# A change to a kernel

A Trainium2 kernel in Tile for eight cores. Each change is traced through the code before it is run; then its result is given, and at the end why.

## The inputs

From the reference program:

~~~python
D_MODEL = 2048
BATCH = 1
SEQ = 512
DEPTH = 1
GRID_W = 64
MIX_WIDTH = D_MODEL
CONV_WIDTH = MIX_WIDTH // 2
NA_HEADS = 16
NA_HEAD_DIM = (MIX_WIDTH - CONV_WIDTH) // NA_HEADS
NA_WIDTH = NA_HEADS * NA_HEAD_DIM
CONV_KERNEL = 31
WIN_ROWS_MAX = 8
WIN_COLS = 16
D_FF = 4 * D_MODEL
IN_COLS = 2 * CONV_WIDTH + 3 * NA_WIDTH
RMS_EPS = 1e-6
LN_EPS = 1e-5
NEG_INF = -1e30
kernel_name = "hybrid_conv_natten_encoder"
_drawn_inputs = setup_float32
def setup_float32(seed: int = 0) -> dict:
    key = jax.random.key(0)
    ks = jax.random.split(key, 16)
    f32 = jnp.float32
    x = jax.random.normal(ks[0], (BATCH, SEQ, D_MODEL), f32)
    w_in = jax.random.normal(ks[1], (DEPTH, D_MODEL, IN_COLS), f32) * D_MODEL ** -0.5
    w_dw = jax.random.normal(ks[2], (DEPTH, CONV_KERNEL, CONV_WIDTH), f32) * CONV_KERNEL ** -0.5
    b_dw = jax.random.normal(ks[3], (DEPTH, CONV_WIDTH), f32) * 0.01
    conv_ln_g = 1.0 + 0.05 * jax.random.normal(ks[4], (DEPTH, CONV_WIDTH), f32)
    conv_ln_b = 0.01 * jax.random.normal(ks[5], (DEPTH, CONV_WIDTH), f32)
    rpb = 0.02 * jax.random.normal(ks[6], (DEPTH, NA_HEADS, 2 * WIN_ROWS_MAX - 1, 2 * WIN_COLS - 1), f32)
    w_out = jax.random.normal(ks[7], (DEPTH, MIX_WIDTH, D_MODEL), f32) * MIX_WIDTH ** -0.5
    w_up = jax.random.normal(ks[8], (DEPTH, D_MODEL, D_FF), f32) * D_MODEL ** -0.5
    w_down = jax.random.normal(ks[9], (DEPTH, D_FF, D_MODEL), f32) * D_FF ** -0.5
    pre_mix_g = 1.0 + 0.05 * jax.random.normal(ks[10], (DEPTH, D_MODEL), f32)
    post_mix_g = 1.0 + 0.05 * jax.random.normal(ks[11], (DEPTH, D_MODEL), f32)
    pre_mlp_g = 1.0 + 0.05 * jax.random.normal(ks[12], (DEPTH, D_MODEL), f32)
    post_mlp_g = 1.0 + 0.05 * jax.random.normal(ks[13], (DEPTH, D_MODEL), f32)
    return {"x": x, "w_in": w_in, "w_dw": w_dw, "b_dw": b_dw, "conv_ln_g": conv_ln_g,
            "conv_ln_b": conv_ln_b, "rpb": rpb, "w_out": w_out, "w_up": w_up, "w_down": w_down,
            "pre_mix_g": pre_mix_g, "post_mix_g": post_mix_g, "pre_mlp_g": pre_mlp_g,
            "post_mlp_g": post_mlp_g}
def setup_float32(seed=0):
    import zlib
    import numpy as np
    out = dict(_drawn_inputs(seed))
    spreads = {}
    factors = {'b_dw': 4.321, 'conv_ln_b': 7.182, 'rpb': 8.0}
    for name, (base, spread) in spreads.items():
        noise = np.random.default_rng([zlib.crc32(name.encode()), seed]).standard_normal(out[name].shape)
        drawn = base * np.exp(spread * noise) if base else spread * noise
        out[name] = __import__('jax').numpy.asarray(drawn.astype(out[name].dtype))
    for name, factor in factors.items():
        out[name] = (out[name] * factor).astype(out[name].dtype)
    return out
def setup_inputs():
    return {k: jnp.asarray(v).astype(jnp.bfloat16) for k, v in setup_float32(0).items()}
~~~

## The kernel

This version passes the check below.

~~~python
from contextlib import ExitStack
from concourse import mybir
import concourse.bass as bass
from concourse.masks import make_identity
AX = ("core_a", "core_b", "hbm")
BF = mybir.dt.bfloat16
F32 = mybir.dt.float32
ALU = mybir.AluOpType
ACTF = mybir.ActivationFunctionType
AXX = mybir.AxisListType.X
GROUPS = [list(range(8))]
NEG = -1.0e30
def input_shard_spec():
    return {
        "x": (None, AX, None),
        "w_up": (None, None, AX),
        "w_down": (None, AX, None),
        "w_dw": (None, None, AX),
        "b_dw": (None, AX),
        "rpb": (None, AX, None, None),
    }
def kernel(tc, ins, outs):
    nc = tc.nc
    ins = {k: v[:] for k, v in ins.items()}
    out = outs[0]
    x, w_in, w_out = ins["x"][0], ins["w_in"][0], ins["w_out"][0]
    w_up, w_down = ins["w_up"][0], ins["w_down"][0]
    SYNC = mybir.DependencyInfo(mybir.DependencyClass.Sync, mybir.DependencyReason.DATA)
    ET = mybir.EngineType
    with (
        tc.tile_pool(name="sb", bufs=1) as sb,
        tc.tile_pool(name="wk", bufs=2) as wk,
        tc.tile_pool(name="ps", bufs=1, space=bass.MemoryType.PSUM) as ps,
        tc.tile_pool(name="dr", bufs=1, space=bass.MemoryType.DRAM) as dr,
        ExitStack() as stack,
    ):
        stack.enter_context(tc.manual_schedule(engines={ET.PE, ET.DVE, ET.Activation, ET.Pool, ET.SP}))
        hist = []
        def after(inst, *deps):
            for d in deps:
                tc.add_manual_dep(inst.ins, d.ins.name, SYNC, reason="order")
            return inst
        def load(dst, src, depth=4, dep=None):
            d = nc.sync.dma_start(dst, src)
            if len(hist) >= depth:
                after(d, hist[-depth])
            if dep is not None:
                after(d, dep)
            hist.append(d)
            return d
        def bank(i, shape, dt, name):
            return ps.tile(shape, dt, tag=f"b{i}", name=name)
        def bc(ap, shape, axis):
            return ap.unsqueeze(axis).broadcast_to(shape)
        def opened(stream, outs_, n):
            return tc.collective(replica_groups=GROUPS, shared_outs=outs_, sems=n, stream=stream)
        def send(cc, i, dst, src, **kw):
            inc = cc.remote_dma_broadcast_einops(dst, src, remote_sem=cc.sems[i], **kw)
            cc.wait_inc(cc.sems[i], inc, acquire=[dst])
        def gather(dst, src, stream, repeat="R p f -> S p R f", **kw):
            with tc.collective(replica_groups=GROUPS, shared_outs=[dst], sems=1, stream=stream) as cc:
                inc = cc.remote_dma_broadcast_einops(dst, src, remote_sem=cc.sems[0], **(({"repeat": repeat} if repeat else {}) | kw))
                cc.wait_inc(cc.sems[0], inc, acquire=[dst])
        xo = sb.tile([64, 2048], BF, name="xo")
        nc.sync.dma_start(xo[:, 0:1024], x[:, 0:1024])
        pva = sb.tile([16, 128], BF, name="pva")
        nc.scalar.dma_start(xo[:, 1024:2048], x[:, 1024:2048])
        nc.scalar.dma_start(pva[:], ins["pre_mix_g"].rearrange("o (k p) -> (o k) p", p=128))
        pid = nc.sync.partition_id()
        win = sb.tile([128, 16, 5, 128], BF, name="win", tag="B")
        win_v = w_in.rearrange("(k p) (s c) -> p k s c", p=128, s=5)
        def load_win(k0, k1, s, **kw):
            return load(win[:, k0:k1, s, :], win_v[:, k0:k1, s, bass.ds(pid * 128, 128)], **kw)
        wl = [[load_win(4 * p, 4 * p + 4, s, depth=5) for s in (2, 3, 4)] for p in range(4)]
        for s in (1, 0):
            for q in range(4):
                load_win(4 * q, 4 * q + 4, s)
        zpad = sb.tile([1, 16], BF, name="zpad")
        nc.vector.memset(zpad[:], 0.0)
        junk = sb.tile([128, 512], BF, name="junk")
        nc.vector.memset(junk[:], 0.0)
        ident = sb.tile([128, 128], BF, name="ident")
        make_identity(nc, ident[:])
        rpbd = dr.tile([946], BF, name="rpbd")
        nc.scalar.dma_start(rpbd[0:8].unsqueeze(0), zpad[:, 0:8])
        nc.scalar.dma_start(rpbd[938:946].unsqueeze(0), zpad[:, 8:16])
        nc.scalar.dma_start(rpbd[8:938], ins["rpb"].flatten())
        pv = sb.tile([80, 128], BF, name="pv")
        nc.scalar.dma_start(pv[48:79, :], ins["w_dw"][0])
        nc.scalar.dma_start(pv[79:80, :], ins["b_dw"])
        nc.scalar.dma_start(pv[0:16, :], ins["pre_mlp_g"].rearrange("o (k p) -> (o k) p", p=128))
        nc.scalar.dma_start(pv[16:32, :], ins["post_mix_g"].rearrange("o (k p) -> (o k) p", p=128))
        nc.scalar.dma_start(pv[32:40, :], ins["conv_ln_g"].rearrange("o (k p) -> (o k) p", p=128))
        nc.scalar.dma_start(pv[40:48, :], ins["conv_ln_b"].rearrange("o (k p) -> (o k) p", p=128))
        ones_f = sb.tile([128, 128], F32, name="ones_f")
        nc.vector.memset(ones_f[:], 1.0)
        eps6 = sb.tile([128, 1], F32, name="eps6")
        nc.vector.memset(eps6[:], 1e-6)
        onesm = sb.tile([128, 128], BF, name="onesm")
        nc.vector.memset(onesm[:], 1.0 / 1024)
        onesd = sb.tile([128, 128], BF, name="onesd")
        nc.vector.memset(onesd[:], 1.0 / 2048)
        dmy = sb.tile([128, 1], F32, name="dmy")
        nc.scalar.activation(dmy[:], eps6[:], ACTF.Ln)
        nc.scalar.activation(dmy[:], eps6[:], ACTF.Exp)
        warm = bank(7, [128, 512], F32, "warm")
        def warmup(n):
            for _ in range(n):
                nc.tensor.matmul(warm[:], junk[:, 0:128], junk[:], start=True, stop=True)
        warmup(5)
        gpp = bank(6, [128, 16], BF, "gpp")
        nc.tensor.transpose(gpp[:], pva[:], ident[0:16, 0:16])
        g_pre = sb.tile([128, 16], F32, name="g_pre")
        nc.vector.tensor_copy(g_pre[:], gpp[:])
        xop = bank(5, [128, 16, 64], BF, "xop")
        xgo = sb.tile([128, 16, 64], BF, name="xgo")
        xg = [sb.tile([128, 8, 4, 64], BF, name=f"xg{p}", tag=f"C{p}") for p in range(4)]
        rb = sb.tile([128, 512], F32, name="rb", tag="rb")
        rbr = rb[:].rearrange("p (r n) -> p r n", r=8)
        xblk = ExitStack()
        xcc = xblk.enter_context(opened("x", [t_[:] for t_ in xg] + [rbr], 5))
        def send_x(p, *deps):
            sl = slice(4 * p, 4 * p + 4)
            ev = nc.vector.tensor_tensor(out=xgo[:, sl, :], in0=xop[:, sl, :],
                                         in1=bc(g_pre[:, sl], [128, 4, 64], 2), op=ALU.mult)
            after(ev, *deps)
            send(xcc, p, xg[p][:].rearrange("p r k n -> p r (k n)"), xgo[:, sl, :].rearrange("p k n -> p (k n)"),
                 repeat="R p f -> S p R f")
        for p in range(4):
            for m in range(4 * p, 4 * p + 4):
                nc.tensor.transpose(xop[:, m, :], xo[:, 128 * m : 128 * m + 128], ident[0:64, 0:64])
            if p < 2:
                send_x(p)
        warmup(7)
        Lr = sb.tile([128, 2, 249], BF, name="Lr")
        base = rpbd[:]
        flip = sb.tile([128, 128], BF, name="flip")
        nc.gpsimd.memset(flip[:], 0.0)
        nc.gpsimd.affine_select(out=flip[:], in_=flip[:], compare_op=ALU.not_equal, fill=1.0,
                                base=-127, pattern=[[1, 128]], channel_multiplier=1)
        msk = sb.tile([128, 3, 32], F32, name="msk")
        nc.gpsimd.memset(msk[:], 0.0)
        def keep(ap, n, step, base_, mult):
            nc.gpsimd.affine_select(out=ap, in_=ap, compare_op=ALU.is_ge, fill=NEG, base=base_,
                                    pattern=[[step, n]], channel_multiplier=mult)
        keep(msk[:, 0, :], 32, 8, 71, -1)
        keep(msk[:, 0, 16:32], 16, -8, 8 * (7 - 16), 1)
        keep(msk[:, 1, :], 32, 8, 7, -1)
        keep(msk[:, 1, :], 32, -8, 8 * 15, 1)
        keep(msk[:, 2, 0:16], 16, 8, 8 * (-16) + 71, -1)
        keep(msk[:, 2, 16:32], 16, -8, 8 * 7, 1)
        for h in range(2):
            nc.gpsimd.dma_start(
                Lr[:, h, :],
                bass.AP(base.tensor, base.offset + h * 465, [[1, 16], [31, 8], [1, 249]]),
            )
        send_x(2, wl[1][1])
        send_x(3)
        acc = {s: bank(b, [128, 512], F32, f"acc{s}") for s, b in ((2, 2), (3, 3), (4, 4))}
        def proj(s, ks):
            for k in ks:
                nc.tensor.matmul(acc[s][:].rearrange("p (r n) -> p r n", r=8), win[:, k, s, :],
                                 xg[k // 4][:, :, k % 4, :], start=k == 0, stop=k == 15)
        for s in (2, 3, 4):
            proj(s, range(0, 4))
        for s in (2, 3, 4):
            proj(s, range(4, 8))
        ss = sb.tile([64, 4], F32, name="ss")
        sqj = sb.tile([64, 1024], BF, name="sqj", tag="bm0")
        nc.scalar.activation(sqj[:], xo[:, 0:1024], ACTF.Square, accum_out=ss[:, 0:1])
        nc.scalar.activation(sqj[:], xo[:, 1024:2048], ACTF.Square, accum_out=ss[:, 1:2])
        nc.vector.tensor_tensor(out=ss[:, 2:3], in0=ss[:, 0:1], in1=ss[:, 1:2], op=ALU.add)
        rdg = sb.tile([64, 64], F32, name="rdg")
        nc.vector.tensor_scalar(out=rdg[:], in0=ident[0:64, 0:64], scalar1=ss[:, 2:3], scalar2=None, op0=ALU.mult)
        rbp = bank(6, [128, 64], F32, "rbp")
        nc.tensor.matmul(rbp[:], ones_f[0:64, :], rdg[:], start=True, stop=True)
        rbo = sb.tile([128, 64], F32, name="rbo")
        nc.scalar.activation(rbo[:], rbp[:], ACTF.Ln, scale=1.0 / 2048, bias=eps6[:])
        nc.scalar.activation(rbo[:], rbo[:], ACTF.Exp, scale=-0.5)
        send(xcc, 4, rbr, rbo[:], repeat="R p f -> S p R f")
        xblk.close()
        xT = sb.tile([128, 16, 64], BF, name="xT")
        nc.scalar.copy(xT[:], xop[:])
        pvp = bank(7, [128, 80], BF, "pvp")
        nc.tensor.transpose(pvp[:, 0:80], pv[:], ident[0:80, 0:80])
        pvt = sb.tile([128, 80], F32, name="pvt")
        nc.vector.tensor_copy(pvt[:], pvp[:, 0:80])
        g_mlp, g_post = pvt[:, 0:16], pvt[:, 16:32]
        ln_g, ln_b, wdw_t, bdw_t = pvt[:, 32:40], pvt[:, 40:48], pvt[:, 48:79], pvt[:, 79:80]
        Lps = bank(1, [128, 2, 249], F32, "Lps")
        nc.tensor.matmul(Lps[:].rearrange("p a b -> p (a b)"), flip[:], Lr[:].rearrange("p a b -> p (a b)"),
                         start=True, stop=True)
        Lf = sb.tile([128, 2, 264], F32, name="Lf", tag="Lf")
        nc.gpsimd.memset(Lf[:], 0.0)
        nc.vector.tensor_copy(Lf[:, :, 0:249], Lps[:])
        bm = [sb.tile([128, 3, 256], F32, name=f"bm{h}", tag=f"bm{h}") for h in range(2)]
        for h in range(2):
            for kind, shift in ((0, 8), (1, 0), (2, -8)):
                lo = max(0, -shift)
                hi = min(32, 32 - shift)
                dst = bm[h][:, kind, :].rearrange("p (c r) -> p c r", r=8)
                lf = Lf[:, h, 0:248].rearrange("p (r c) -> p c r", c=31)
                n_main = min(hi, 31 - shift)
                nc.gpsimd.tensor_tensor(
                    out=dst[:, lo:n_main, :],
                    in0=lf[:, lo + shift : n_main + shift, :],
                    in1=msk[:, kind, lo:n_main].unsqueeze(2).broadcast_to([128, n_main - lo, 8]),
                    op=ALU.add,
                )
                if n_main < hi:
                    lf1 = Lf[:, h, 1:249].rearrange("p (r c) -> p c r", c=31)
                    nc.gpsimd.tensor_tensor(
                        out=dst[:, n_main:hi, :],
                        in0=lf1[:, n_main + shift - 1 : hi + shift - 1, :],
                        in1=msk[:, kind, n_main:hi].unsqueeze(2).broadcast_to([128, hi - n_main, 8]),
                        op=ALU.add,
                    )
                if lo > 0:
                    nc.gpsimd.memset(dst[:, 0:lo, :], NEG)
                if hi < 32:
                    nc.gpsimd.memset(dst[:, hi:32, :], NEG)
        i32 = sb.tile([128, 32], BF, name="i32")
        nc.vector.tensor_copy(i32[:], ident[:, 0:32])
        for b in range(1, 4):
            nc.vector.tensor_tensor(out=i32[:], in0=i32[:], in1=ident[:, 32 * b : 32 * b + 32], op=ALU.add)
        dg = sb.tile([128, 31, 32], BF, name="dg")
        wdh = sb.tile([128, 31], F32, name="wdh")
        nc.vector.tensor_scalar(out=wdh[:], in0=wdw_t, scalar1=0.5, scalar2=None, op0=ALU.mult)
        nc.gpsimd.tensor_tensor(
            out=dg[:], in0=i32[:].unsqueeze(1).broadcast_to([128, 31, 32]),
            in1=wdh[:].unsqueeze(2).broadcast_to([128, 31, 32]), op=ALU.mult)
        up = sb.tile([128, 544], BF, name="up")
        nc.gpsimd.memset(up[:], 0.0)
        for s in (2, 3, 4):
            proj(s, range(8, 12))
        for s in (2, 3, 4):
            proj(s, range(12, 16))
        qkv = {}
        for s in (2, 3, 4):
            qkv[s] = sb.tile([128, 512], BF, name=f"qkv{s}")
            cr = lambda a: a.rearrange("p (r c) -> p r c", r=8)
            nc.vector.tensor_tensor(out=qkv[s][:].rearrange("p (c r) -> p r c", r=8), in0=cr(acc[s][:]), in1=cr(rb[:]),
                                    op=ALU.mult)
        qT, kT, vT = qkv[2], qkv[3], qkv[4]
        acc[1] = bank(5, [128, 512], F32, "acc1")
        acc[0] = bank(6, [128, 512], F32, "acc0")
        wins = (0, 64, 192, 256)
        kinds = (0, 1, 1, 2)
        vblk = ((0, 1), (4, 5), (5, 6), (2, 3))
        yatt = sb.tile([128, 8, 64], BF, name="yatt")
        sc_banks = ((2, 3), (4, 1))
        pT_banks = (7, 0, 7, 0)
        o_banks = (2, 3)
        pn = {}
        spsd = {}
        sxd = {}
        proj(1, range(0, 10))
        def scores(jp, h):
            sps = bank(sc_banks[jp][h], [128, 2, 256], F32, "sps")
            for jj in range(2):
                j = 2 * jp + jj
                nc.tensor.matmul(sps[:, jj, :], qT[64 * h : 64 * h + 64, 128 * j : 128 * j + 128],
                                 kT[64 * h : 64 * h + 64, wins[j] : wins[j] + 256], start=True, stop=True)
            spsd[jp, h] = sps
        def soft_a(jp, h):
            sps = spsd[jp, h]
            S = wk.tile([128, 2, 256], F32, name="S")
            nmx = wk.tile([128, 2], F32, name="nmx", bufs=4)
            sm = wk.tile([128, 2], F32, name="sm", bufs=4)
            pe = wk.tile([128, 2, 256], BF, name="pe")
            for jj in range(2):
                nc.vector.scalar_tensor_tensor(out=S[:, jj, :], in0=sps[:, jj, :], scalar=0.125,
                                               in1=bm[h][:, kinds[2 * jp + jj], :], op0=ALU.mult, op1=ALU.add)
            nc.vector.tensor_reduce(out=nmx[:], in_=S[:], axis=AXX, op=ALU.max, negate=True)
            for jj in range(2):
                nc.scalar.activation(pe[:, jj, :], S[:, jj, :], ACTF.Exp, bias=nmx[:, jj : jj + 1],
                                     accum_out=sm[:, jj : jj + 1])
            sxd[jp, h] = (pe, sm)
        def soft_b(jp, h):
            pe, sm = sxd[jp, h]
            rs = wk.tile([128, 2], F32, name="rs", bufs=4)
            pnt = wk.tile([128, 2, 256], BF, name="pnt", bufs=4)
            nc.vector.reciprocal(rs[:], sm[:])
            for jj in range(2):
                nc.vector.tensor_scalar(out=pnt[:, jj, :], in0=pe[:, jj, :], scalar1=rs[:, jj : jj + 1],
                                        scalar2=None, op0=ALU.mult)
            pn[jp, h] = pnt
        scores(0, 0)
        scores(0, 1)
        scores(1, 0)
        proj(1, range(10, 16))
        vps = bank(0, [128, 7, 128], BF, "vps")
        for i, st in enumerate((0, 128, 256, 384, 64, 192, 320)):
            nc.tensor.transpose(vps[:, i, :], vT[:, st : st + 128], ident[:])
        scores(1, 1)
        def pv_tile(j):
            jp, jj = j // 2, j % 2
            if jj == 0:
                opsd[jp] = bank(o_banks[jp], [128, 2, 128], F32, "ops")
            ptp = bank(pT_banks[j], [128, 2, 2, 128], BF, "ptp")
            for h in range(2):
                for kb in range(2):
                    nc.tensor.transpose(ptp[:, h, kb, :], pn[jp, h][:, jj, 128 * kb : 128 * kb + 128], ident[:])
            pT = wk.tile([128, 2, 2, 128], BF, name="pT")
            nc.scalar.copy(pT[:], ptp[:])
            return pT
        def pv_mm(j, pT):
            jp, jj = j // 2, j % 2
            ops = opsd[jp]
            for kb in range(2):
                for h in range(2):
                    nc.tensor.matmul(ops[64 * h : 64 * h + 64, jj, :],
                                     vn[:, vblk[j][kb], 64 * h : 64 * h + 64], pT[:, h, kb, :],
                                     start=kb == 0, stop=kb == 1)
        def pv_out(jp):
            nc.vector.tensor_copy(yatt[:, :, 32 * jp : 32 * jp + 32].rearrange("p r c -> p c r"),
                                  opsd[jp][:].rearrange("p j (c r) -> p (j c) r", r=8))
        opsd = {}
        proj(0, range(0, 13))
        soft_a(0, 0)
        soft_a(0, 1)
        vn = sb.tile([128, 7, 128], BF, name="vn")
        nc.scalar.copy(vn[:], vps[:])
        soft_b(0, 0)
        soft_a(1, 0)
        gsc = sb.tile([128, 512], F32, name="gsc", tag="gsc")
        nc.vector.tensor_tensor(out=gsc[:], in0=acc[1][:], in1=rb[:], op=ALU.mult)
        th = sb.tile([128, 512], F32, name="th", tag="th")
        nc.scalar.activation(th[:], gsc[:], ACTF.Tanh, scale=0.5)
        soft_b(0, 1)
        soft_a(1, 1)
        thr = sb.tile([128, 512], F32, name="thr", tag="asc")
        nc.vector.scalar_tensor_tensor(out=thr[:], in0=th[:], scalar=1.0, in1=rb[:], op0=ALU.add, op1=ALU.mult)
        p0 = pv_tile(0)
        p1 = pv_tile(1)
        proj(0, range(13, 16))
        nc.vector.tensor_tensor(out=up[:, 15:527], in0=acc[0][:], in1=thr[:], op=ALU.mult)
        soft_b(1, 0)
        soft_b(1, 1)
        pv_mm(0, p0)
        pv_mm(1, p1)
        pv_out(0)
        cb = [bank(b, [128, 512], F32, f"cb{i}") for i, b in enumerate((5, 6, 4, 1))]
        def conv_taps(rounds):
            for s in rounds:
                for c in range(4):
                    j = 4 * s + c
                    if j >= 31:
                        continue
                    for i in range(4):
                        nc.tensor.matmul(cb[i][32 * c : 32 * c + 32, :], dg[32 * i : 32 * i + 32, j, :],
                                         up[32 * i : 32 * i + 32, j : j + 512], start=s == 0, stop=(j + 4 >= 31),
                                         tile_position=(32 * i, 32 * c))
        conv_taps(range(0, 5))
        p2_ = pv_tile(2)
        p3_ = pv_tile(3)
        conv_taps(range(5, 8))
        pv_mm(2, p2_)
        pv_mm(3, p3_)
        ra = sb.tile([128, 8, 64], BF, name="ra")
        U = sb.tile([128, 2, 8, 64], BF, name="U")
        yblk = ExitStack()
        ycc = yblk.enter_context(opened("y", [ra[:], U[:, 0, :, :]], 2))
        csl = [wk.tile([128, 512], BF, name="cs", bufs=4) for _ in range(4)]
        pv_out(1)
        send(ycc, 0, ra[:], yatt[:], rearrange="R P S F -> S P R F")
        nc.scalar.copy(csl[1][:], cb[1][:])
        nc.vector.tensor_copy(csl[0][:], cb[0][:])
        nc.scalar.copy(csl[3][:], cb[3][:])
        nc.vector.tensor_copy(csl[2][:], cb[2][:])
        cv = bank(0, [128, 512], F32, "cv")
        for i in (1, 0, 3, 2):
            nc.tensor.matmul(cv[32 * i : 32 * i + 32, :], i32[:], csl[i][:], start=True, stop=True)
        yc = sb.tile([128, 8, 64], BF, name="yc")
        nc.vector.tensor_scalar(out=yc[:].rearrange("p s n -> p (s n)"), in0=cv[:], scalar1=bdw_t, scalar2=None, op0=ALU.add)
        send(ycc, 1, U[:, 0, :, :], yc[:], rearrange="R P S F -> S P R F")
        yblk.close()
        hr = [sb.tile([128, 8, 4, 64], BF, name=f"hr{p}", tag=f"C{p}") for p in range(4)]
        hblk = ExitStack()
        hcc = hblk.enter_context(opened("h", [t_[:] for t_ in hr], 4))
        nc.scalar.activation(dmy[:], sxd[1, 1][1][:, 1:2], ACTF.Ln)
        nc.scalar.activation(dmy[:], eps6[:], ACTF.Exp)
        woA = sb.tile([128, 4, 2048], BF, name="woA", tag="A")
        wot = [woA[:, 0:2], woA[:, 2:4]] + [sb.tile([128, 2, 2048], BF, name=f"wo{i}", tag=f"w{i}")[:] for i in range(6)]
        wo_v = w_out.rearrange("(k p) c -> p k c", p=128)
        order = list(range(8, 16)) + [4, 5, 6, 7, 0, 1, 2, 3]
        for k in order:
            for hf in range(2):
                load(wot[k // 2][:, k % 2, 1024 * hf : 1024 * hf + 1024], wo_v[:, k, 1024 * hf : 1024 * hf + 1024])
        wu = sb.tile([128, 16, 1024], BF, name="wu")
        wu_v = w_up.rearrange("(k p) c -> p k c", p=128)
        for k in range(4):
            load(wu[:, k, :], wu_v[:, k, :])
        gpm = sb.tile([128, 256], BF, name="gpm")
        gsrc = ins["post_mlp_g"]
        nc.gpsimd.dma_start(gpm[:], bass.AP(gsrc.tensor, gsrc.offset, [[256, 8], [0, 16], [1, 256]]))
        xg2 = sb.tile([128, 16, 64], BF, name="xg2")
        nc.gpsimd.tensor_tensor(out=xg2[:], in0=xT[:], in1=bc(g_mlp, [128, 16, 64], 2), op=ALU.mult)
        g12 = sb.tile([128, 16], F32, name="g12")
        nc.gpsimd.tensor_tensor(out=g12[:], in0=g_mlp, in1=g_post, op=ALU.mult)
        lnh = sb.tile([128, 16], F32, name="lnh")
        nc.gpsimd.tensor_scalar(out=lnh[:], in0=pvt[:, 32:48], scalar1=0.5, scalar2=None, op0=ALU.mult)
        mx = [bank(b, [128, 8, 64], F32, f"mx{i}") for i, b in enumerate((2, 3))]
        rc = sb.tile([128, 8, 64], BF, name="rc")
        def mixmm(ks, ms=range(16)):
            for k in ks:
                rhs = ra[:, k - 8, :] if k >= 8 else rc[:, k, :]
                for m in ms:
                    nc.tensor.matmul(mx[m // 8][:, m % 8, :], wot[k // 2][:, k % 2, 128 * m : 128 * m + 128], rhs,
                                     start=(k == order[0] and m % 8 == 0), stop=(k == order[-1]), skip_group_check=True)
        mixmm(range(8, 11))
        u = U[:, 0, :, :]
        nc.scalar.activation(U[:, 1, 0:4, :], u[:, 0:4, :], ACTF.Square)
        nc.vector.tensor_tensor(out=U[:, 1, 4:8, :], in0=u[:, 4:8, :], in1=u[:, 4:8, :], op=ALU.mult)
        st = bank(0, [128, 2, 64], F32, "st")
        for R in range(8):
            nc.tensor.matmul(st[:], onesm[:], U[:, :, R, :], start=R == 0, stop=R == 7)
        mixmm(range(11, 16))
        mv = sb.tile([128, 2, 64], F32, name="mv")
        nc.vector.tensor_copy(mv[:], st[:])
        var = sb.tile([128, 64], F32, name="var")
        nc.vector.tensor_tensor(out=var[:], in0=mv[:, 0, :], in1=mv[:, 0, :], op=ALU.mult)
        nc.vector.tensor_tensor(out=var[:], in0=mv[:, 1, :], in1=var[:], op=ALU.subtract)
        nc.vector.tensor_scalar(out=var[:], in0=var[:], scalar1=0.0, scalar2=1e-5, op0=ALU.max, op1=ALU.add)
        rstd = sb.tile([128, 64], F32, name="rstd")
        nc.scalar.activation(rstd[:], var[:], ACTF.Ln)
        nc.scalar.activation(rstd[:], rstd[:], ACTF.Exp, scale=-0.5)
        n1 = sb.tile([128, 8, 64], F32, name="n1", tag="gsc")
        hh = sb.tile([128, 8, 64], F32, name="hh", tag="th")
        tt = sb.tile([128, 8, 64], F32, name="tt", tag="asc")
        nc.vector.tensor_tensor(out=n1[:], in0=u, in1=bc(mv[:, 0, :], [128, 8, 64], 1), op=ALU.subtract)
        nc.scalar.activation(dmy[:], rstd[:, 0:1], ACTF.Ln)
        nc.scalar.activation(dmy[:], eps6[:], ACTF.Tanh)
        halves = (slice(4, 8), slice(0, 4))
        fl = lambda a: a.rearrange("p a b -> p (a b)")
        for hs in halves:
            nc.vector.tensor_tensor(out=n1[:, hs, :], in0=n1[:, hs, :], in1=bc(lnh[:, hs], [128, 4, 64], 2), op=ALU.mult)
        for hs in halves:
            nc.vector.tensor_tensor(out=hh[:, hs, :], in0=n1[:, hs, :], in1=bc(rstd[:], [128, 4, 64], 1), op=ALU.mult)
            nc.vector.tensor_tensor(out=hh[:, hs, :], in0=hh[:, hs, :],
                                    in1=bc(lnh[:, 8 + hs.start : 8 + hs.stop], [128, 4, 64], 2), op=ALU.add)
            nc.scalar.activation(tt[:, hs, :], hh[:, hs, :], ACTF.Tanh)
        for hs in halves:
            nc.vector.scalar_tensor_tensor(out=fl(rc[:, hs, :]), in0=fl(tt[:, hs, :]), scalar=1.0, in1=fl(hh[:, hs, :]),
                                           op0=ALU.add, op1=ALU.mult)
        nc.scalar.activation(dmy[:], tt[:, 0, 0:1], ACTF.Ln, scale=0.0, bias=eps6[:])
        nc.scalar.activation(dmy[:], eps6[:], ACTF.Exp)
        mixmm([4, 5, 6, 7])
        sqm = sb.tile([128, 16, 64], BF, name="sqm", tag="Lf")
        mG = sb.tile([128, 16, 64], BF, name="mG", tag="mG")
        mg1 = sb.tile([128, 16, 64], BF, name="mg1", tag="rb")
        msb = bank(0, [128, 64], F32, "msb")
        for q in range(4):
            mixmm([0, 1, 2, 3], range(4 * q, 4 * q + 4))
            sl, bsl = slice(4 * q, 4 * q + 4), slice(4 * (q % 2), 4 * (q % 2) + 4)
            nc.scalar.activation(sqm[:, sl, :], mx[q // 2][:, bsl, :], ACTF.Square)
            nc.vector.tensor_tensor(out=mG[:, sl, :], in0=mx[q // 2][:, bsl, :],
                                    in1=bc(g12[:, sl], [128, 4, 64], 2), op=ALU.mult)
            if q > 0:
                for m in range(4 * q - 4, 4 * q):
                    nc.tensor.matmul(msb[:], onesd[:], sqm[:, m, :], start=m == 0, stop=False)
        for m in range(12, 16):
            nc.tensor.matmul(msb[:], onesd[:], sqm[:, m, :], start=False, stop=m == 15)
        r1 = sb.tile([128, 64], F32, name="r1")
        nc.scalar.activation(r1[:], msb[:], ACTF.Ln, bias=eps6[:])
        nc.scalar.activation(r1[:], r1[:], ACTF.Exp, scale=-0.5)
        hT = sb.tile([128, 16, 64], BF, name="hT", tag="bm0")
        for p in range(4):
            sl = slice(4 * p, 4 * p + 4)
            nc.vector.tensor_tensor(out=hT[:, sl, :], in0=mG[:, sl, :], in1=bc(r1[:], [128, 4, 64], 1), op=ALU.mult)
            hp = nc.vector.tensor_tensor(out=hT[:, sl, :], in0=hT[:, sl, :], in1=xg2[:, sl, :], op=ALU.add)
            send(hcc, p, hr[p][:].rearrange("p r k n -> p r (k n)"), hT[:, sl, :].rearrange("p k n -> p (k n)"),
                 repeat="R p f -> S p R f")
            if p == 0:
                h0 = hp
        hblk.close()
        for k in range(4, 16):
            load(wu[:, k, :], wu_v[:, k, :], dep=h0 if k == 4 else None)
        wdB = sb.tile([128, 4, 2048], BF, name="wdB", tag="B")
        wdt = [wdB[:, 0:2], wdB[:, 2:4]]
        wd_v = w_down.rearrange("(k p) c -> p k c", p=128)
        wd2 = [sb.tile([128, 2, 2048], BF, name=f"wd{i}", tag=f"w{i}") for i in range(2)]
        wdt += [w[:] for w in wd2]
        for k in range(8):
            load(wdt[k // 2][:, k % 2, :], wd_v[:, k, :])
        for i in range(2):
            nc.vector.tensor_tensor(out=mg1[:, 8 * i : 8 * i + 8, :], in0=mx[i][:],
                                    in1=bc(g_post[:, 8 * i : 8 * i + 8], [128, 8, 64], 2), op=ALU.mult)
        x1 = sb.tile([128, 16, 64], BF, name="x1", tag="bm1")
        nc.vector.tensor_tensor(out=mg1[:], in0=mg1[:], in1=bc(r1[:], [128, 16, 64], 1), op=ALU.mult)
        nc.vector.tensor_tensor(out=x1[:], in0=mg1[:], in1=xT[:], op=ALU.add)
        i16 = sb.tile([128, 16], BF, name="i16")
        nc.gpsimd.tensor_copy(i16[:], ident[:, 0:16])
        for b in range(1, 8):
            nc.gpsimd.tensor_tensor(out=i16[:], in0=i16[:], in1=ident[:, 16 * b : 16 * b + 16], op=ALU.add)
        blkf = sb.tile([128, 128], F32, name="blkf")
        nc.gpsimd.tensor_scalar(out=blkf[:].rearrange("p (a b) -> p a b", a=8),
                                in0=bc(i16[:], [128, 8, 16], 1),
                                scalar1=1.0 / 2048, scalar2=None, op0=ALU.mult)
        ft = sb.tile([128, 8, 4, 8, 16], BF, name="ft", tag="A")
        f = [ft[:, c] for c in range(8)]
        def up_half(g, banks):
            ub = [bank(b, [128, 512], F32, f"ub{b}") for b in banks]
            for k in range(16):
                for c in range(4):
                    nc.tensor.matmul(ub[c][:], wu[:, k, 128 * (4 * g + c) : 128 * (4 * g + c) + 128],
                                     hr[k // 4][:, :, k % 4, :], start=k == 0, stop=k == 15)
            for c in range(4):
                rl = wk.tile([128, 512], BF, name="rl")
                nc.scalar.activation(rl[:], ub[c][:], ACTF.Relu)
                rv = rl[:].rearrange("p (o t i) -> p o t i", o=8, t=4)
                nc.vector.tensor_tensor(out=f[4 * g + c].rearrange("p t o i -> p o t i"), in0=rv, in1=rv, op=ALU.mult)
        up_half(0, (4, 5, 6, 1))
        x1n = sb.tile([64, 2048], BF, name="x1n", tag="w4")
        for half in range(2):
            xnp = bank((0, 7)[half], [64, 8, 128], BF, "xnp")
            for m in range(8):
                nc.tensor.transpose(xnp[:, m, :], x1[:, 8 * half + m, :], ident[:])
            nc.vector.tensor_copy(x1n[:, 1024 * half : 1024 * half + 1024], xnp[:])
        x1d = dr.tile([64, 2048], BF, name="x1d")
        nc.sync.dma_start(x1d[:], x1n[:])
        xn = sb.tile([128, 4, 256], BF, name="xn")
        for j in range(8):
            nc.sync.dma_start(xn[16 * j : 16 * j + 16, :, :],
                              x1d[:].rearrange("(t i) (j f) -> j i t f", t=4, j=8)[j])
        up_half(1, (2, 3, 4, 5))
        s2 = sb.tile([128, 4], F32, name="s2")
        sqj2 = sb.tile([128, 256], BF, name="sqj2")
        for t in range(4):
            nc.scalar.activation(sqj2[:], xn[:, t, :], ACTF.Square, accum_out=s2[:, t : t + 1])
        e4 = sb.tile([128, 4], F32, name="e4")
        def second_norm():
            p2 = bank(7, [128, 4], F32, "p2")
            nc.tensor.matmul(p2[:], blkf[:], s2[:], start=True, stop=True)
            m2 = sb.tile([128, 4], F32, name="m2")
            nc.vector.tensor_scalar(out=m2[:], in0=p2[:], scalar1=1e-6, scalar2=None, op0=ALU.add)
            nc.vector.scalar_tensor_tensor(out=e4[:], in0=m2[:], scalar=1e-6, in1=m2[:], op0=ALU.mult, op1=ALU.mult)
        rsdd, y0d, evd, outs_done = {}, {}, {}, {}
        fsd = {}
        def tail_a(t):
            rsd = rsdd[t]
            fs = wk.tile([128, 4], F32, name="fs")
            sqf = wk.tile([128, 256], BF, name="sqf")
            y0 = wk.tile([128, 256], F32, name="y0", bufs=1)
            fsd[t] = (fs, y0, nc.scalar.activation(sqf[:], rsd[:], ACTF.Square, accum_out=fs[:, 0:1]))
            nc.vector.tensor_tensor(out=y0[:], in0=rsd[:], in1=gpm[:], op=ALU.mult)
        def tail_b(t):
            fs, y0, _ = fsd[t]
            fp = bank(0, [128, 1], F32, "fp")
            nc.tensor.matmul(fp[:], blkf[:], fs[:, 0:1], start=True, stop=True)
            nc.scalar.activation(fs[:, 1:2], fp[:], ACTF.Ln, bias=e4[:, t : t + 1])
            nc.scalar.activation(fs[:, 2:3], fs[:, 1:2], ACTF.Exp, scale=-0.5)
            fin = wk.tile([128, 256], BF, name="fin")
            nc.vector.scalar_tensor_tensor(out=fin[:], in0=y0[:], scalar=fs[:, 2:3], in1=xn[:, t, :],
                                           op0=ALU.mult, op1=ALU.add)
            ev = sb.tile([128, 2048], BF, name="ev", tag=f"w{4 + t % 2}")
            evd[t] = ev
            if t < 3:
                gather(ev[:], fin[:], "fin", repeat="R (j i) f -> S (R i) (j f)", sizes={"j": 8, "i": 16})
            else:
                for h in range(2):
                    gather(ev[:, 1024 * h : 1024 * h + 1024], fin[64 * h : 64 * h + 64, :], f"fin{h}",
                           repeat="R (j i) f -> S (R i) (j f)", sizes={"j": 4, "i": 16})
        out_v = out[0].rearrange("(o t i) d -> t o i d", o=8, t=4)
        def write(t, dep=None):
            ev = evd[t]
            for h in range(1 if t < 3 else 2):
                cs = slice(0, 2048) if t < 3 else slice(1024 * h, 1024 * h + 1024)
                d = nc.sync.dma_start(out_v[t][:, :, cs], ev[:, cs])
                if dep is not None:
                    after(d, dep)
        nb = 0
        for t in range(4):
            part = sb.tile([128, 2048], BF, name="part", tag=f"w{2 + t % 2}")
            rsd = wk.tile([128, 256], BF, name="rsd")
            rsdd[t] = rsd
            for n in range(4):
                db = bank((6, 1, 2, 3, 4, 5)[nb % 6], [128, 512], F32, "db")
                nb += 1
                for k in range(8):
                    nc.tensor.matmul(db[:], f[k][:, t, :, :].rearrange("p o i -> p (o i)"),
                                     wdt[k // 2][:, k % 2, 512 * n : 512 * n + 512], start=k == 0, stop=k == 7)
                if n == 2 and t > 0:
                    tail_b(t - 1)
                    if t < 3:
                        write(t - 1)
                nc.vector.tensor_copy(part[:, 512 * n : 512 * n + 256], db[:, 0:256])
                nc.scalar.copy(part[:, 512 * n + 256 : 512 * n + 512], db[:, 256:512])
                if n % 2 == 1 or t == 3:
                    c0 = 512 * n if t == 3 else 512 * (n - 1)
                    j = (512 * (n + 1) - c0) // 256
                    src = part[:, c0 : 512 * (n + 1)]
                    dst = rsd[c0 // 16 : c0 // 16 + 16 * j, :]
                    with tc.collective(replica_groups=GROUPS, shared_outs=[dst], shared_ins=[src], sems=1,
                                       stream=f"rs{n}") as cc:
                        inc = cc.remote_dma_broadcast_einops(dst, src, remote_sem=cc.sems[0],
                                                             reduce="R (S i) (j f) -> S (j i) f", op=ALU.add,
                                                             sizes={"S": 8, "i": 16, "j": j})
                        cc.wait_inc(cc.sems[0], inc, acquire=[dst], acquire_for_writing=[src])
                if n == 0 and t == 0:
                    second_norm()
                if n == 1 and t > 0:
                    tail_a(t - 1)
        tail_a(3)
        write(2, fsd[3][2])
        tail_b(3)
        write(3)
~~~

## The check

Each version is built for the chip and then run in the instruction-level simulator with its race detector on. The run must end, and the outputs must be finite and agree with the reference within bounds. A version can fail by a data race, a semaphore race, a deadlock, NaN or inf, wrong values, a read of memory that it has not written, or a refusal by the build. The simulator fills memory that was never written with NaN and refuses most reads of bytes that still belong to an earlier tile. Tile gives a tile its slot at its first write; tiles of one tag take their slots in the order in which the code first writes them, while other ready work may be reordered; a deadlock over slots is found when the kernel is built. The race detector takes semaphore waits and drains, with what follows from them, as order. Queue order serves between TensorE's matmuls and transposes, except in the row-tile case below; on another engine it does not order a compute instruction's write after an earlier compute instruction's read, whatever the distance. It also counts as data races, when nothing orders them, two engines on one PSUM bank and 32-partition quadrant, reads included; two matmuls from different row tiles of one tiling mode into one bank and quadrant; and two Pool instructions in which different Q7 cores both read or both write the same 16 partitions, the cores being counted from each operand's start partition. A wait on an engine's compute instruction covers its earlier compute instructions. Most reads of SBUF or PSUM bytes last written under another tensor's name are refused, padding included.

## Change 1, to the kernel above

~~~diff
--- before.py
+++ after.py
@@ -65,7 +65,14 @@
         nc.sync.dma_start(xo[:, 0:1024], x[:, 0:1024])
         pva = sb.tile([16, 128], BF, name="pva")
         nc.scalar.dma_start(xo[:, 1024:2048], x[:, 1024:2048])
-        nc.scalar.dma_start(pva[:], ins["pre_mix_g"].rearrange("o (k p) -> (o k) p", p=128))
+        nc.sync.dma_start(pva[:], ins["pre_mix_g"].rearrange("o (k p) -> (o k) p", p=128))
+        woA = sb.tile([128, 4, 2048], BF, name="woA", tag="A")
+        wot = [woA[:, 0:2], woA[:, 2:4]] + [sb.tile([128, 2, 2048], BF, name=f"wo{i}", tag=f"w{i}")[:] for i in range(6)]
+        wo_v = w_out.rearrange("(k p) c -> p k c", p=128)
+        def load_wo(k, hf):
+            load(wot[k // 2][:, k % 2, 1024 * hf : 1024 * hf + 1024], wo_v[:, k, 1024 * hf : 1024 * hf + 1024])
+        for hf in range(2):
+            load_wo(8, hf)
         pid = nc.sync.partition_id()
         win = sb.tile([128, 16, 5, 128], BF, name="win", tag="B")
         win_v = w_in.rearrange("(k p) (s c) -> p k s c", p=128, s=5)
@@ -100,19 +107,17 @@
         nc.vector.memset(onesm[:], 1.0 / 1024)
         onesd = sb.tile([128, 128], BF, name="onesd")
         nc.vector.memset(onesd[:], 1.0 / 2048)
-        dmy = sb.tile([128, 1], F32, name="dmy")
-        nc.scalar.activation(dmy[:], eps6[:], ACTF.Ln)
-        nc.scalar.activation(dmy[:], eps6[:], ACTF.Exp)
-        warm = bank(7, [128, 512], F32, "warm")
+        nc.scalar.preload_act_table_set("natural_log_exp_and_others")
+        warm = bank(6, [128, 512], F32, "warm")
         def warmup(n):
             for _ in range(n):
                 nc.tensor.matmul(warm[:], junk[:, 0:128], junk[:], start=True, stop=True)
         warmup(5)
-        gpp = bank(6, [128, 16], BF, "gpp")
+        gpp = bank(2, [128, 16], BF, "gpp")
         nc.tensor.transpose(gpp[:], pva[:], ident[0:16, 0:16])
         g_pre = sb.tile([128, 16], F32, name="g_pre")
         nc.vector.tensor_copy(g_pre[:], gpp[:])
-        xop = bank(5, [128, 16, 64], BF, "xop")
+        xop = [bank(b, [128, 4, 64], BF, f"xop{p}") for p, b in enumerate((5, 0, 1, 7))]
         xgo = sb.tile([128, 16, 64], BF, name="xgo")
         xg = [sb.tile([128, 8, 4, 64], BF, name=f"xg{p}", tag=f"C{p}") for p in range(4)]
         rb = sb.tile([128, 512], F32, name="rb", tag="rb")
@@ -121,14 +126,14 @@
         xcc = xblk.enter_context(opened("x", [t_[:] for t_ in xg] + [rbr], 5))
         def send_x(p, *deps):
             sl = slice(4 * p, 4 * p + 4)
-            ev = nc.vector.tensor_tensor(out=xgo[:, sl, :], in0=xop[:, sl, :],
+            ev = nc.vector.tensor_tensor(out=xgo[:, sl, :], in0=xop[p][:],
                                          in1=bc(g_pre[:, sl], [128, 4, 64], 2), op=ALU.mult)
             after(ev, *deps)
             send(xcc, p, xg[p][:].rearrange("p r k n -> p r (k n)"), xgo[:, sl, :].rearrange("p k n -> p (k n)"),
                  repeat="R p f -> S p R f")
         for p in range(4):
             for m in range(4 * p, 4 * p + 4):
-                nc.tensor.transpose(xop[:, m, :], xo[:, 128 * m : 128 * m + 128], ident[0:64, 0:64])
+                nc.tensor.transpose(xop[p][:, m % 4, :], xo[:, 128 * m : 128 * m + 128], ident[0:64, 0:64])
             if p < 2:
                 send_x(p)
         warmup(7)
@@ -177,10 +182,12 @@
         rbo = sb.tile([128, 64], F32, name="rbo")
         nc.scalar.activation(rbo[:], rbp[:], ACTF.Ln, scale=1.0 / 2048, bias=eps6[:])
         nc.scalar.activation(rbo[:], rbo[:], ACTF.Exp, scale=-0.5)
+        nc.scalar.preload_act_table_set("exp_and_others")
         send(xcc, 4, rbr, rbo[:], repeat="R p f -> S p R f")
         xblk.close()
         xT = sb.tile([128, 16, 64], BF, name="xT")
-        nc.scalar.copy(xT[:], xop[:])
+        for p in range(4):
+            nc.scalar.copy(xT[:, 4 * p : 4 * p + 4, :], xop[p][:])
         pvp = bank(7, [128, 80], BF, "pvp")
         nc.tensor.transpose(pvp[:, 0:80], pv[:], ident[0:80, 0:80])
         pvt = sb.tile([128, 80], F32, name="pvt")
@@ -378,15 +385,12 @@
         hr = [sb.tile([128, 8, 4, 64], BF, name=f"hr{p}", tag=f"C{p}") for p in range(4)]
         hblk = ExitStack()
         hcc = hblk.enter_context(opened("h", [t_[:] for t_ in hr], 4))
-        nc.scalar.activation(dmy[:], sxd[1, 1][1][:, 1:2], ACTF.Ln)
-        nc.scalar.activation(dmy[:], eps6[:], ACTF.Exp)
-        woA = sb.tile([128, 4, 2048], BF, name="woA", tag="A")
-        wot = [woA[:, 0:2], woA[:, 2:4]] + [sb.tile([128, 2, 2048], BF, name=f"wo{i}", tag=f"w{i}")[:] for i in range(6)]
-        wo_v = w_out.rearrange("(k p) c -> p k c", p=128)
+        nc.scalar.preload_act_table_set("natural_log_exp_and_others")
         order = list(range(8, 16)) + [4, 5, 6, 7, 0, 1, 2, 3]
         for k in order:
             for hf in range(2):
-                load(wot[k // 2][:, k % 2, 1024 * hf : 1024 * hf + 1024], wo_v[:, k, 1024 * hf : 1024 * hf + 1024])
+                if k != 8:
+                    load_wo(k, hf)
         wu = sb.tile([128, 16, 1024], BF, name="wu")
         wu_v = w_up.rearrange("(k p) c -> p k c", p=128)
         for k in range(4):
@@ -429,8 +433,7 @@
         hh = sb.tile([128, 8, 64], F32, name="hh", tag="th")
         tt = sb.tile([128, 8, 64], F32, name="tt", tag="asc")
         nc.vector.tensor_tensor(out=n1[:], in0=u, in1=bc(mv[:, 0, :], [128, 8, 64], 1), op=ALU.subtract)
-        nc.scalar.activation(dmy[:], rstd[:, 0:1], ACTF.Ln)
-        nc.scalar.activation(dmy[:], eps6[:], ACTF.Tanh)
+        nc.scalar.preload_act_table_set("exp_and_others")
         halves = (slice(4, 8), slice(0, 4))
         fl = lambda a: a.rearrange("p a b -> p (a b)")
         for hs in halves:
@@ -443,8 +446,7 @@
         for hs in halves:
             nc.vector.scalar_tensor_tensor(out=fl(rc[:, hs, :]), in0=fl(tt[:, hs, :]), scalar=1.0, in1=fl(hh[:, hs, :]),
                                            op0=ALU.add, op1=ALU.mult)
-        nc.scalar.activation(dmy[:], tt[:, 0, 0:1], ACTF.Ln, scale=0.0, bias=eps6[:])
-        nc.scalar.activation(dmy[:], eps6[:], ACTF.Exp)
+        nc.scalar.preload_act_table_set("natural_log_exp_and_others")
         mixmm([4, 5, 6, 7])
         sqm = sb.tile([128, 16, 64], BF, name="sqm", tag="Lf")
         mG = sb.tile([128, 16, 64], BF, name="mG", tag="mG")
~~~

### Trace

1. Hunks in order.
 - `pva` load: moves from the scalar queue to the sync queue.
 - `woA`, `wot`, `wo_v`: moved up. A new `load_wo` issues two loads of k=8 through `load`, so `hist` gains two entries before the `win` loads.
 - Start-up: `dmy` and its Ln/Exp pair become `preload_act_table_set("natural_log_exp_and_others")`. `warm` goes from bank 7 to 6, `gpp` from 6 to 2.
 - `xop`: one [128,16,64] tile in bank 5 becomes four [128,4,64] tiles in banks 5, 0, 1, 7.
 - `send_x` and the transposes: index `xop[p]` and `m % 4`.
 - After `rbo`: preload of `exp_and_others`; the `xT` copy becomes four copies.
 - Before the w_out loads: preload replaces a `dmy` pair; the loop skips k=8.
 - Around the tanh section: two more preloads replace two `dmy` pairs.

2. `pva`. The destination is [16,128] BF in SBUF, which the sync queue may write. Its reader is `nc.tensor.transpose(gpp[:], pva[:], ident[0:16, 0:16])`, later in code, and Tile tracks that read after write by tile. Closed by the tracked access.

3. Early w_out loads. `load_wo(8, hf)` writes `wot[4][:, 0, 1024*hf : 1024*hf+1024]`. `wot[0]` and `wot[1]` are views of `woA`, so `wot[4]` is `wo2`, tag w2. Does another tile hold w2 then? The other users of w2 are `part` for t=0 and t=2, both later. The slot is free, and the order in that tag stays `wo2`, `part`, `part`.
 `load_wo` closes over `wot` and `wo_v`, both defined above it; `load` and `hist` exist too.

4. Is every w_out half still written once? The later loop covers `order` = 8..15, 4..7, 0..3 with `if k != 8`, so 30 loads there and 2 early make 32, one for each of 16 k and 2 halves. `mixmm(range(8, 11))` first reads k=8 at `wot[4][:, 0, ...]`, written under the name `wo2`, and waits for both DMAs. k=9 fills `wot[4][:, 1, ...]` later. Closed.

5. `hist` arithmetic. After the two early loads the length is 2. The `wl` loads use depth 5: the first three find 2, 3 and 4 entries and take no dependency. The fourth finds 5 and waits on entry 0, an early w_out load. The last of the twelve sits at entry 13 and waits on entry 9 - 1 = 8... recounted: 13 entries precede it, so `hist[-5]` is entry 8. The following loads use depth 4. Every `hist` dependency points to an earlier DMA on the same queue whose source is an input, so these dependencies alone form no cycle. `wl[1][1]` is taken from the list of returned DMAs, not from `hist`, so `send_x(2, wl[1][1])` keeps its meaning.

6. Space. The tags A and w0..w5 are the same with the same shapes; only `dmy` goes. The PSUM tags remain b0..b7, each tile at most one bank: `xop[p]` is 4·64·2 = 512 bytes. No growth.

7. Bank successors, each tag with one slot:
 - b6: `warm`, `rbp`, `acc0`. `warmup(7)` is issued before the `rbp` matmul on TensorE. `warm` has no reader.
 - b2: `gpp`, `acc2`. VectorE copies `gpp` to `g_pre`; `proj(2, range(0,4))` must wait for that release.
 - b5: `xop[0]`, `acc1`.
 - b0: `xop[1]`, `vps`.
 - b1: `xop[2]`, `Lps`, later `sps`.
 - b7: `xop[3]`, `pvp`, later `ptp`.
 First writes stand in this order in the code.

8. Can the new waits close a cycle? `pvp` now waits for the fourth `xT` copy. That copy follows the `rbo` activations on ScalarE, which need the `rbp` matmul. TensorE issues `rbp` before `pvp`, and `rbp` needs only `rdg` and the end of `warm`. `rdg` follows `send_x(3)` on VectorE, which needs `xop[3]`, transposed long before. `send_x(2)` waits on `wl[1][1]`, which needs only older loads. `Lps` waits for the third copy, also earlier on ScalarE. `acc1` and `vps` follow in code. No edge points back.

9. PSUM collisions. Could VectorE in `send_x(p)` and ScalarE in the `xT` copies read one bank together? Both readers are of the same tile `xop[p]`; Tile serializes same-bank pairs of engines within a tensor. TensorE transposing group p+1 while VectorE reads group p now goes to another bank, so the split removes a conflict rather than adding one. Next tiles in each bank wait for the release, which depends on all accessors.

10. Row tiles. `warm` contracts 128 rows; `rbp` contracts 64 rows from partition 0. `gpp` contracts 16 rows from partition 0 and `acc2` 128. The `xop` transposes use partitions 0..63, all from row position 0. No bank gets two different row positions of one tiling mode from these moves.

11. Transpose semantics. `xop[p][:, m % 4, :]` for p=0 takes m=0..3 to columns 0, 64, 128, 192; p=2 takes m=8..11 and p=3 takes m=12..15 to the same offsets. Each run is 64 BF elements, even and 4-byte aligned, which the Trainium skill's PSUM page requires for a 2-byte transpose to land at its own addresses. The `send_x` input [128,4,64] matches `xgo[:, sl, :]` and the broadcast gain. The four copies fill `xT` at 0:4, 4:8, 8:12, 12:16. All 16 groups are written before `xg2` reads `xT`.

12. Removed `dmy` work. Does any use remain? The four pairs and the allocation are all in removed lines. Did a removed activation carry a needed wait? Their inputs were `eps6`, a ScalarE accumulator output in `sm`, `rstd` and `tt`; the latter three are ScalarE products, and nothing consumes `dmy`. `eps6` is now first read by ScalarE at `rbo`, where Tile emits the wait for the VectorE memset.

13. Table sets. The skill's ScalarE page says `natural_log_exp_and_others` holds exp and ln, and `exp_and_others` holds exp and tanh. Ln at `rbo` follows the first preload; softmax Exp and the gate Tanh follow the second; `rstd` Ln/Exp follow the third; the Tanh section the fourth; `r1` and the tail Ln/Exp the fifth. Relu is in every set. Whether Square is in both is not listed, but the page says the back end puts a load before any activation that needs one. The method's own acceptance of a name string is not shown; no printed line contradicts it. It takes no tensor operand, so it adds no access to race on.

14. Weighing: the riskiest new access is `pvp` overwriting bank 7 after `xop[3]`, closed by the release over both readers and by ScalarE reaching its copy without needing `pvp`. The early w2 write is closed by the absence of an earlier w2 tile. The residue is the unseen preload method. The forecast is a pass.

Verdict before the run: it passes the check (chance of passing: 85 in 100).

### Result

The version passed the check.

## Why change 1 passed

A near version deadlocked:

~~~text
concourse.bass_interp.DeadlockException: Deadlock detected!
Tile gpp_179 (needed by I-180, InstMatmult from kernel.py::117) is waiting for a slot of tag 'b6' of pool 'ps' (bufs=1); all of that tag's slots are held by warm_173.
If the tiles on a line above must be live at the same time, raise bufs= for their tag or give some of them another tag.
Core 0, ins I-182, InstTensorCopy from kernel.py::119 deadlocked waiting for instruction I-180, InstMatmult from kernel.py::117 to complete in instruction I-182
Core 0, ins I-196, InstMatmult from kernel.py::136 deadlocked waiting for instruction I-180, InstMatmult from kernel.py::117 to start in instruction I-196
[cut]
~~~

From that version to this one:

~~~diff
--- before.py
+++ after.py
@@ -114,5 +114,5 @@
                 nc.tensor.matmul(warm[:], junk[:, 0:128], junk[:], start=True, stop=True)
         warmup(5)
-        gpp = bank(6, [128, 16], BF, "gpp")
+        gpp = bank(2, [128, 16], BF, "gpp")
         nc.tensor.transpose(gpp[:], pva[:], ident[0:16, 0:16])
         g_pre = sb.tile([128, 16], F32, name="g_pre")
~~~

The tightest place is the life of `warm`. The one tile is written by `warmup(5)` and again by `warmup(7)`, after the `xop` transposes, so its slot in b6 cannot be released before those last seven matmuls. The kernel keeps TensorE in written order through `manual_schedule`. Any tile that follows `warm` in b6 must therefore be first written after `warmup(7)`.

`gpp = bank(2, [128, 16], BF, "gpp")` keeps that true. `gpp` is first written between the two warm-ups, but in b2, where it comes first and `acc2` follows. The next b6 tile, `rbp`, is written after `warmup(7)`.

The near version put `gpp` in b6. Its message names the pair: `gpp_179` waits for a slot of tag 'b6' held by `warm_173`. I-180, the `gpp` transpose, waits for `warmup(7)` to finish, and `warmup(7)` stands behind I-180 in TensorE's order. I-182, the copy to `g_pre`, waits for I-180 to complete; I-196, likely one of the `xop` transposes, waits for it to start.

The kernel before the change had `warm` in b7 and `gpp` in b6, with `pvp` following in b7 only after `warmup(7)`. The deciding rule, one slot per tag held until the tile's last access, comes from the message together with the code. A deadlock that Tile finds gives no program, so nothing would reach a chip.

The trace in hindsight. Step 7 decided it by placing `warmup(7)` before the `rbp` matmul and `gpp` in b2. It did not say that `warm` is still live when `gpp` is written, and step 14 ranked `pvp` as riskiest instead.

Step 10 is false: "No bank gets two different row positions". Bank 1 gets `xop[2]`, contracting partitions 0 to 63, and later the `sps` of `scores(1, 1)`, contracting 64 to 127. `Lps` lies between them in tag b1, and its release keeps the two apart.

Step 8 says that `rbp` needs only `rdg` and the end of `warm`; its matmul also reads `ones_f`, which VectorE sets earlier, so no cycle follows.

Step 13 left open whether `preload_act_table_set` accepts its name strings; the pass settles that for the build and simulator only.

To carry over. When a change moves PSUM tiles between single-slot tags, check that no other tile of the tag is first written between an earlier tile's first and last use on an engine kept in written order.
